# A change to a kernel

A Trainium2 kernel in raw Bass. Each change is traced through the code before it is run; then its result is given, and at the end why.

## The inputs

From the reference program:

~~~python
D_MODEL = 1024
BATCH = 1
SEQ = 1024
DEPTH = 1
POOL_WINDOWS = (2, 4, 8, 16)
POOL_GROUPS = len(POOL_WINDOWS)
POOL_WIDTH = D_MODEL
POOL_GROUP_DIM = POOL_WIDTH // POOL_GROUPS
SSM_EXPAND = 2
SSM_INNER = SSM_EXPAND * D_MODEL
SSM_HEAD_DIM = 64
SSM_HEADS = SSM_INNER // SSM_HEAD_DIM
SSM_GROUPS = 8
SSM_HEADS_PER_GROUP = SSM_HEADS // SSM_GROUPS
SSM_STATE = 128
SSM_CONV = 4
SSM_CHUNK = 128
SSM_CONV_DIM = SSM_INNER + 2 * SSM_GROUPS * SSM_STATE
SSM_NORM_GROUP = SSM_INNER // SSM_GROUPS
N_BRANCHES = 2
SPLITS = (
    POOL_WIDTH,
    POOL_WIDTH + SSM_INNER,
    POOL_WIDTH + SSM_INNER + SSM_CONV_DIM,
    POOL_WIDTH + SSM_INNER + SSM_CONV_DIM + SSM_HEADS,
    POOL_WIDTH + SSM_INNER + SSM_CONV_DIM + SSM_HEADS + D_MODEL,
)
IN_COLS = POOL_WIDTH + SSM_INNER + SSM_CONV_DIM + SSM_HEADS + N_BRANCHES * D_MODEL
PEER_HEADS = 8
PEER_KEYS = 128
PEER_EXPERTS = PEER_KEYS * PEER_KEYS
PEER_QUERY = 256
PEER_HALF = PEER_QUERY // 2
PEER_TOPK = 16
def setup_inputs(seed: int = 0) -> dict:
    key = jax.random.key(seed)
    ks = jax.random.split(key, 20)
    f32 = jnp.float32
    nrm = lambda k, shape, scale: jax.random.normal(k, shape, f32) * scale
    dt0 = jnp.exp(jax.random.uniform(ks[6], (DEPTH, SSM_HEADS), f32)
                  * (math.log(0.1) - math.log(0.001)) + math.log(0.001))
    return {
        "x": nrm(ks[0], (BATCH, SEQ, D_MODEL), 1.0),
        "w_in": nrm(ks[1], (DEPTH, D_MODEL, IN_COLS), D_MODEL ** -0.5),
        "pool_w": nrm(ks[2], (DEPTH, POOL_GROUPS, POOL_GROUP_DIM, POOL_GROUP_DIM), POOL_GROUP_DIM ** -0.5),
        "pool_scale": 1.0 + nrm(ks[3], (DEPTH, POOL_WIDTH), 0.02),
        "conv_w": nrm(ks[4], (DEPTH, SSM_CONV, SSM_CONV_DIM), SSM_CONV ** -0.5),
        "conv_b": nrm(ks[5], (DEPTH, SSM_CONV_DIM), 0.02),
        "dt_bias": dt0 + jnp.log(-jnp.expm1(-dt0)),
        "a_log": jnp.log(jax.random.uniform(ks[7], (DEPTH, SSM_HEADS), f32, 1.0, 16.0)),
        "d_skip": 1.0 + nrm(ks[8], (DEPTH, SSM_HEADS), 0.02),
        "ssm_norm_w": 1.0 + nrm(ks[9], (DEPTH, SSM_INNER), 0.02),
        "ssm_out": nrm(ks[10], (DEPTH, SSM_INNER, D_MODEL), SSM_INNER ** -0.5),
        "w_out": nrm(ks[11], (DEPTH, D_MODEL, D_MODEL), D_MODEL ** -0.5 * DN_BETA),
        "ln1_g": 1.0 + nrm(ks[12], (DEPTH, D_MODEL), 0.02),
        "ln1_b": nrm(ks[13], (DEPTH, D_MODEL), 0.02),
        "w_q": nrm(ks[14], (DEPTH, D_MODEL, PEER_HEADS * PEER_QUERY), D_MODEL ** -0.5),
        "sub_keys": nrm(ks[15], (DEPTH, 2, PEER_KEYS, PEER_HALF), PEER_HALF ** -0.5),
        "expert_u": nrm(ks[16], (DEPTH, PEER_EXPERTS, D_MODEL), D_MODEL ** -0.5),
        "expert_v": nrm(ks[17], (DEPTH, PEER_EXPERTS, D_MODEL), DN_BETA),
        "ln2_g": 1.0 + nrm(ks[18], (DEPTH, D_MODEL), 0.02),
        "ln2_b": nrm(ks[19], (DEPTH, D_MODEL), 0.02),
    }
def setup_inputs(seed=0):
    import zlib
    import numpy as np
    out = dict(_drawn_inputs(seed))
    spreads = {}
    factors = {'pool_scale': 3.237, 'd_skip': 3.517, 'ssm_norm_w': 2.791, 'ln2_g': 2.907, 'ln2_b': 2.842}
    for name, (base, spread) in spreads.items():
        noise = np.random.default_rng([zlib.crc32(name.encode()), seed]).standard_normal(out[name].shape)
        drawn = base * np.exp(spread * noise) if base else spread * noise
        out[name] = __import__('jax').numpy.asarray(drawn.astype(out[name].dtype))
    for name, factor in factors.items():
        out[name] = (out[name] * factor).astype(out[name].dtype)
    return out
~~~

## The kernel

This version passes the check below. Parts that the changes do not touch are left out, as marked.

~~~python
from contextlib import ExitStack
import concourse.bass as bass
from concourse import mybir
ALU = mybir.AluOpType
ACT = mybir.ActivationFunctionType
AX = mybir.AxisListType
F32 = mybir.dt.float32
U32 = mybir.dt.uint32
ds = bass.ds
P = 128
SEQ = 1024
D = 1024
KD = D // P
T = 256
NT = T // P
CHUNK = (1, 1, 2, 2, 2)
NC = len(CHUNK)
TILES = SEQ // P
FIRST = [sum(CHUNK[:c]) for c in range(NC + 1)]
WINDOWS = (2, 4, 8, 16)
HALO = 16
INNER = 2 * D
HEADS = 32
HD = 64
GROUPS = 8
HG = HEADS // GROUPS
GW = HG * HD
TAPS = 4
PH = 8
# ... lines 30 to 36 stand in the diff
LOWEST = -3.4028234663852886e38
RING = 4
AJ = 4
BA, BC, BW, BD = 8 * AJ, 12, 4, 8
BLOCKS = BA + BC + BW + BD
MA, MC, MW, MD = 12, 8, 4, 8
TA, TW, TD = 12, 4, 8
ROWS = 12
DIAGS = 8
LEAD = 28
PAIRED = 800
GROUP = 4
LEAD2 = 7
WIDE = 10
AHEAD = 5
TILE = PH * TOPK
PAIRS = TILES * TILE
WIDTHS = ((128, 28, 16, 42, 24), (40, 6, 6, 12, 12), (88, 16, 10, 34, 32), (124, 26, 16, 40, 38), (128, 28, 16, 42, 42))
EARLY = 24
BEGIN = [EARLY + sum(map(sum, WIDTHS[1:c])) - (0 if c else sum(WIDTHS[0])) for c in range(NC)]
END = EARLY + sum(map(sum, WIDTHS[1:]))
PA, PC, PW, PD = 32, 7, 16, 42
# ... lines 59 to 61 left out
EDGES = (0, ATC, ATW, ATD, ATD + PD, ATD + 2 * PD)
def step(c, off):
    stage = max(n for n in range(5) if EDGES[n] <= max(off, 0))
    length = EDGES[stage + 1] - EDGES[stage]
    return BEGIN[c] + sum(WIDTHS[c][:stage]) + (off - EDGES[stage]) * WIDTHS[c][stage] // length
def position(p):
    c = max(c for c in range(NC) if BEGIN[c] <= p)
    at = p - BEGIN[c]
    for stage, width in enumerate(WIDTHS[c]):
        if at < width:
            return c, EDGES[stage] + at * (EDGES[stage + 1] - EDGES[stage]) // width
        at -= width
# ... lines 74 to 78 left out
CONV = (0, 1, 3, 4)
# ... lines 80 to 100 left out
def where(q):
    tile = q // TILE
    c = max(c for c in range(NC) if FIRST[c] <= tile)
    return c, tile - FIRST[c], q // TOPK - FIRST[c] * PH
# ... lines 105 to 116 left out
def assign_rows():
# ... lines 118 to 127 left out
    at = 0
    for p in range(PAIRED + 1):
        steps = [(0, p)] if p < PAIRED else []
        while at < PAIRED and step_of_v(at) == p:
            steps.append((1, at))
            at += 1
# ... lines 134 to 137 left out
    pairs = []
    for q in range(PAIRED, PAIRS):
        count[on_pe[q]] += 1
        pairs.append((q, on_pe[q], count[on_pe[q]]))
    return on_pe, order, pairs
ON_PE, ORDER, BOTH = assign_rows()
PLACE = {(table, q): n for n, (table, q, _, _) in enumerate(ORDER)}
PE_ORDER = [q for q in range(PAIRS) if ON_PE[q]]
PE_NUMBER = {q: n for n, q in enumerate(PE_ORDER)}
def build(nc, x, xt, wblocks, wdt, poolw, pscale, convw, convb, dtb, alog, dskip, normw,
          ln1g, ln1b, ln2g, ln2b, subkt, eu, ev, euv, out):
    with ExitStack() as ctx:
        def sb(name, shape, dt=F32):
            return ctx.enter_context(nc.sbuf_tensor(name, shape, dt))
# ... lines 152 to 164 left out
        subk = sb("subk", [P, 2, KEYS])
# ... lines 166 to 173 left out
        mask4 = mask[:, :].unsqueeze(1).to_broadcast([P, HG, P])
        iota = sb("iota", [P, NCAND])
# ... lines 176 to 194 left out
        merged = sb("merged", [P, KD, T])
        state = sb("state", [P, INNER])
        lexp = sb("lexp", [P, 2, HG, P])
        gps, asb = (lexp[:, b, :, :].rearrange("p h l -> p (h l)").rearrange("p (a t) -> p a t", a=2) for b in range(2))
        pooled = asb
        mm = sb("mm", [P, 2, HG, P])
        praw = mm[:, :, :, :].rearrange("p b h l -> p (b h l)")[:, 0:2 * (HALO + T)].rearrange("p (a t) -> p a t", a=2)
        scr = sb("scr", [P, 4 * (HALO + T)])
        psa, psb = (scr[:, a * 2 * (HALO + T):(a + 1) * 2 * (HALO + T)].rearrange("p (a t) -> p a t", a=2) for a in range(2))
        xd, xdd = (scr[:, a * 2 * GW:(a + 1) * 2 * GW].rearrange("p (b n) -> p b n", b=2) for a in range(2))
        yt1, yt2 = sb("yt1", [P, GW]), sb("yt2", [P, GW])
        NTH = NT * HEADS
        dtv, dte, dtu, dtl = (yt2[:, a * NTH:(a + 1) * NTH] for a in range(4))
        dt_ = sb("dt_", [P, NTH])
        adt = sb("adt", [P, NTH])
        adtc = sb("adtc", [P, NT, 2 * HG])
        nacum, eacum, dst, cdec = (sb(n, [P, NTH]) for n in ("nacum", "eacum", "dst", "cdec"))
        rms = sb("rms", [P, 4])
        rmsr = sb("rmsr", [P, 4])
        late = sb("late", [P, INNER // P * T])
# ... lines 215 to 233 stand in the diff
        stats, mv = sb("stats", [P, NT, 2, 6]), sb("mv", [P, NT, 2])
        lstd = sb("lstd", [P, NT])
        lrst = sb("lrst", [P, NT])
        idx = [sb(f"idx{b}", [P, UNITS, TOPK], U32) for b in range(2)]
        gate = [sb(f"gate{b}", [P, UNITS, TOPK]) for b in range(2)]
        hdot, hgel, hact = (sb(n, [P, 2, TOPK]) for n in ("hdot", "hgel", "hact"))
        rowbuf = sb("rowbuf", [P, ROWS * D])
        rows = [rowbuf[:, r * D:(r + 1) * D] for r in range(ROWS)]
        both = [ring[r][:, :, :].rearrange("p k n -> p (k n)") for r in range(RING)]
        both += [late[:, 0:2 * D], late[:, 2 * D:4 * D], early[:, :], merged[:, :, :].rearrange("p k t -> p (k t)"), zy[:, :],
                 xT[:, :, :].rearrange("p k t -> p (k t)")]
        both += [rowbuf[:, r * D:(r + 2) * D] for r in range(0, ROWS, 2)]
        BOTHS = len(both)
        acc = [sb(f"acc{b}", [P, D]) for b in range(2)]
        vdiag = sb("vdiag", [P, DIAGS, P])
        pstats, pmv = sb("pstats", [P, 2, 6]), sb("pmv", [P, 2])
        pstd, prst = sb("pstd", [P, 1]), sb("prst", [P, 1])
        const_dma = sem("const_dma")
        const_made = sem("const_made")
        dve_ready = sem("dve_ready")
# ... lines 254 to 286 left out
        BANKS = 2
# ... lines 288 to 290 left out
        def spread(ap, n):
            s = list(ap.shape)
            return ap.unsqueeze(len(s)).to_broadcast(s + [n])
        def heads(table, t, j, gg):
            return table[:, ds(t * HEADS + j * 2 * HG + gg * HG, HG)]
        def weave(slots, front, per_slot=1, after=0, rest=True):
            for n, _ in enumerate(slots):
                if n >= after:
                    for _ in range(per_slot):
                        next(front, None)
            if rest:
                for _ in front:
                    pass
# ... lines 304 to 325 left out
        def groups_before(q):
            return q // TOPK if q < PAIRED else PAIRED // TOPK + (q - PAIRED) // GROUP
        def rows_of_pe(q):
            return sum(ON_PE[:q])
        block = ctx.enter_context(nc.Block())
        @block.sync
        def _(sp):
# ... lines 333 to 339 left out
            def load_constants():
                for dst_, src in ((wdt_s[:, :, :], wdt), (dtb_s[:, :], dtb.to_broadcast([P, HEADS])),
                                  (a_s[:, :], alog.to_broadcast([P, HEADS])), (cw[:, :, :], convw),
                                  (cbias[:, :], convb), (psc[:, :], pscale), (nw[:, :], normw),
                                  (dsk[:, :], dskip.to_broadcast([P, HEADS])), (subk[:, :, :], subkt),
                                  (lng2[:, :], ln2g.to_broadcast([P, D]))):
                    sp.dma_start(dst_, src).then_inc(const_dma, 16)
            def load_xt(c):
                sp.dma_start(xT[:, :, 0:CHUNK[c] * P], xt[:, :, ds(FIRST[c] * P, CHUNK[c] * P)]).then_inc(xt_ready, 16)
            def superchunk(c):
# ... lines 350 to 362 left out
                sp.dma_start(lng1, ln1g.to_broadcast([P, D])).then_inc(xres_ready, 16)
                sp.dma_start(lnb1, ln1b.to_broadcast([P, D])).then_inc(xres_ready, 16)
# ... lines 365 to 378 left out
        def _(pool):
# ... lines 380 to 390 left out
            pool.iota(iota[:, :], pattern=[[1, NCAND]], base=0, channel_multiplier=0,
                      allow_small_or_imprecise_dtypes=True).then_inc(const_made, 1)
            for w in range(4):
                pool.iota(pfix[:, w, :], pattern=[[1, 16]], base=1, channel_multiplier=0,
                          allow_small_or_imprecise_dtypes=True).then_inc(const_made, 1)
            for n, (table, q, _, _) in enumerate(ORDER):
                (c, _, u), k = where(q), q % TOPK
# ... lines 398 to 400 left out
                if n >= ROWS:
                    _, _, by_pe, number_ = ORDER[n - ROWS]
                    pool.wait_ge(row_free_pe if by_pe else row_free, number_)
# ... lines 404 to 406 left out
            for n, (q, _, _) in enumerate(BOTH):
                (c, _, u), k = where(q), q % TOPK
# ... lines 409 to 412 left out
                if n == WIDE:
                    pool.wait_ge(row_free, sum(not by_pe for _, _, by_pe, _ in ORDER))
                    pool.wait_ge(row_free_pe, sum(by_pe for _, _, by_pe, _ in ORDER))
                if n >= BOTHS:
                    _, by_pe, number_ = BOTH[n - BOTHS]
                    pool.wait_ge(row_free_pe if by_pe else row_free, number_)
# ... lines 419 to 422 left out
        def _(pe):
# ... lines 424 to 432 left out
            def channels(c, dst_, w, src):
                tc = CHUNK[c] * P
                for ct in range(2):
                    for k in range(KD):
                        last = pe.matmul(dst_[:, ct * tc:(ct + 1) * tc], w[:, k, ct * P:(ct + 1) * P], src[:, k, 0:tc],
                                         start=(k == 0), stop=(k == KD - 1))
                return last
            def tokens(c, dst_, w, src):
                for t in range(CHUNK[c]):
                    for k in range(KD):
                        last = pe.matmul(dst_[:, t * 256:(t + 1) * 256], src[:, k, t * P:(t + 1) * P], w[:, k, :],
# ... lines 444 to 458 left out
            def scan_scores(c, j, s):
# ... lines 460 to 463 left out
                for h in range(HG):
                    last = pe.matmul(lbank[:, h * P:(h + 1) * P],
                                     adtc[:, t, gg * HG + h:gg * HG + h + 1].to_broadcast([P, P]), upper[:, :],
# ... lines 467 to 506 left out
            at = 0
            def until(p):
                nonlocal at
                while at < PAIRS and step_of_v(at) < p:
                    if ON_PE[at]:
                        sum_row(at)
                    at += 1
# ... lines 514 to 532 left out
            def front_a2(c, j):
                o = place(c, j * PA)
                nt = CHUNK[c]
# ... lines 536 to 540 left out
                for t in range(nt):
# ... lines 542 to 550 left out
                for t in range(nt):
# ... lines 552 to 555 left out
                for t in range(nt):
# ... lines 557 to 564 left out
                for s in range(2 * nt):
                    if s < 2 * nt - 1:
# ... lines 567 to 582 left out
            def front_pair(c, q):
# ... lines 584 to 592 left out
                lo, hi = block_in(c, BA // RING, 3 * q + 1), block_in(c, BA // RING, 3 * q + 2)
                dst_ = bank(c, AJ * MA, 2 * q + 1)
                tc = CHUNK[c] * P
                for ct in range(2):
                    for k in range(2 * KD):
                        last = pe.matmul(dst_[:, ct * tc:(ct + 1) * tc], (lo, hi)[k // KD][:, k % KD, ct * P:(ct + 1) * P],
# ... lines 599 to 629 left out
            def front_d(c):
                def query(i, hh):
                    w = block_in(c, (BA + BC + BW) // RING + i, hh)
                    dst_ = bank(c, AJ * MA + MC + MW + i * 4, hh)
                    channels(c, dst_, w, hT).then_inc(block_done, 1)
                def score(i, hh):
                    emptied(pe, c, AJ * MA + MC + MW + i * 4 + hh + 1)
                    dst_ = turn_bank(c, AJ * TA + TW + i * 4, hh)
                    for t in range(CHUNK[c]):
                        for side in range(2):
                            n = t * 2 + side
                            last = pe.matmul(dst_[:, n * KEYS:(n + 1) * KEYS], qT[:, hh % 2, side, t * P:(t + 1) * P],
                                             subk[:, side, :], start=True, stop=True)
# ... lines 643 to 663 left out
                for p in range(16, PD - 8, 2):
                    until(o(p))
                o = place(c, ATD + PD)
# ... lines 667 to 682 left out
                until(o(PD))
# ... lines 684 to 686 left out
            for c in range(NC):
# ... lines 688 to 705 left out
                front_d(c)
            until(PAIRS + LEAD2)
        @block.scalar
        def _(act):
# ... lines 710 to 715 left out
            def silu_conv(c, j, n):
# ... lines 717 to 725 left out
                src = turned(c, j * TA, CONV[n])
                for ct in range(2):
                    last = act.activation(dst_[:, ct, :], src[:, ct * tc:(ct + 1) * tc], ACT.Silu,
# ... lines 729 to 738 left out
            def raw_conv(c, j, n):
                tc = CHUNK[c] * P
                src = filled(c, j * 8 + n + 3, j * MA + n + 2)[:, 0:2 * tc].rearrange("p (a t) -> p a t", a=2)
                tail = ctail[:, ds(j * 8 + n * 2, 2), :]
                act.copy(craw[:, n % 2, :, 3:3 + tc], src).then_inc(main_free, 1)
# ... lines 744 to 761 left out
            at = 0
            def gelu(q, n):
                b, k = q // TOPK % 2, q % TOPK
# ... lines 765 to 769 left out
            def diagonal(q):
                n, g = PE_NUMBER[q], q // TOPK
# ... lines 772 to 774 left out
                act.activation(vdiag[:, n % DIAGS, :], ident[:, :], ACT.Copy,
                               scale=hact[:, g % 2, q % TOPK:q % TOPK + 1]).then_inc(vdiag_ready, 1)
# ... lines 777 to 782 left out
            def until(p):
                nonlocal at
                for o in range(at, p):
                    g, k = divmod(o - 18, TOPK)
                    if k == 0 and 0 <= g < PAIRED // TOPK - 1:
                        gelu(g * TOPK, TOPK)
                    if o < PAIRED:
                        if 0 <= o + AHEAD - LEAD and ON_PE[o + AHEAD - LEAD]:
                            diagonal(o + AHEAD - LEAD)
                    elif o == PAIRED:
                        gelu(PAIRED - TOPK, TOPK)
                        for q in range(PAIRED + AHEAD - LEAD, PAIRED):
                            if ON_PE[q]:
                                diagonal(q)
                    else:
                        if o % GROUP == 0 and o <= PAIRS:
                            gelu(o - GROUP, GROUP)
                        if PAIRED <= o + 1 - LEAD2 < PAIRS and ON_PE[o + 1 - LEAD2]:
                            diagonal(o + 1 - LEAD2)
                    for t in range(TILES):
                        if o == step_of_v((t + 1) * TILE - 1) + 4:
                            tile_std(t)
                        if o == step_of_v((t + 1) * TILE - 1) + 9:
                            tile_out(t)
                at = max(at, p)
            def front_a1(c, j):
# ... lines 809 to 811 left out
                src = filled(c, j * 8 + 1, j * MA)[:, 0:2 * tc].rearrange("p (a t) -> p a t", a=2)
                tail = ptail[:, ds(j * 2, 2), :]
                act.copy(praw[:, :, HALO:HALO + tc], src).then_inc(main_free, 1)
# ... lines 815 to 818 left out
                src = filled(c, j * 8 + 2, j * MA + 1)[:, 0:2 * tc].rearrange("p (a t) -> p a t", a=2)
                act.activation(gps[:, :, 0:tc], src, ACT.Sigmoid).then_inc(main_free, 1)
# ... lines 821 to 835 left out
            def silu_z(c, j, g):
                nt = CHUNK[c]
                src = filled(c, j * 8 + 7 + g, j * MA + 6 + 3 * g)[:, 0:nt * GW].rearrange("p (t n) -> p t n", t=nt)
                act.activation(zs[:, 0:nt, g * GW:(g + 1) * GW], src, ACT.Silu).then_inc(main_free, 1)
            def front_a2(c, j):
                o = place(c, j * PA)
                nt, tc = CHUNK[c], CHUNK[c] * P
# ... lines 843 to 846 left out
                src = turned(c, j * TA, 2)
                for ct in range(2):
                    last = act.activation(asb[:, ct, 0:tc], src[:, ct * tc:(ct + 1) * tc], ACT.Copy,
# ... lines 850 to 858 left out
                for t in range(nt):
                    act.copy(xtok[:, t, :], turned(c, j * TA, 5 + t)[:, :]).then_inc(turn_free, 1)
                act.copy(btok[:, 0:nt, :], turned(c, j * TA, 7)[:, 0:nt * 256].rearrange("p (t n) -> p t n", t=nt)
                         ).then_inc(turn_free, 1)
                until(o(20))
                for t in range(nt):
# ... lines 865 to 892 left out
            def turned_y(c, j):
                tc = CHUNK[c] * P
                for gg in range(2):
                    src = turned(c, j * TA, 10 + gg)
                    for ct in range(2):
                        k = j * 4 + gg * 2 + ct
                        last = act.activation(yT[:, ds(k, 1), 0:tc], src[:, ct * tc:(ct + 1) * tc].unsqueeze(1), ACT.Copy,
# ... lines 900 to 914 left out
            def front_w(c):
# ... lines 916 to 918 left out
                for t in range(CHUNK[c]):
                    for half in range(2):
                        until(o(3 + 4 * t + half))
                        act.wait_ge(w_made, 2 * (FIRST[c] + t) + half + 1)
                        src = main[mains(c, AJ * MA + MC + 2 * t + half) % BANKS]
                        act.copy(hb[c % 2][:, t, half * 512:(half + 1) * 512], src[:, :]).then_inc(main_free, 1)
# ... lines 925 to 927 left out
                for t in range(CHUNK[c]):
                    until(o((12, 15)[t]))
                    for half in range(2):
                        src = turned(c, AJ * TA, 2 * t + half)[:, :].rearrange("p (k l) -> p k l", k=4)
                        act.copy(hT[:, 4 * half:4 * half + 4, t * P:(t + 1) * P], src).then_inc(turn_free, 1)
            def front_d(c):
                def query(i, hh):
                    tc = CHUNK[c] * P
                    src = filled(c, BA + BC + BW + i * 4 + hh + 1, AJ * MA + MC + MW + i * 4 + hh
                                 )[:, 0:2 * tc].rearrange("p (a t) -> p a t", a=2)
                    act.copy(qT[:, hh % 2, :, 0:tc], src).then_inc(main_free, 1)
                def score(i, hh):
                    n = 2 * CHUNK[c]
                    src = turned(c, AJ * TA + TW + i * 4, hh)[:, 0:n * KEYS].rearrange("p (a n) -> p a n", a=n)
                    act.wait_ge(topk_done, c * PH + i * 4 + hh + 1)
                    act.copy(ssb[:, hh % 2, 0:n, :], src).then_inc(turn_free, 1)
# ... lines 944 to 946 left out
                    act.activation(all_, all_, ACT.Exp).then_inc(sm_exp, 1)
                o = place(c, ATD)
                for part in range(2):
                    until(o(1 + part))
                    if c + 1 < NC:
                        front_dt(c + 1, part)
                query(0, 0)
                until(o(3))
                if c + 1 < NC:
                    front_dt(c + 1, 2)
                score(0, 0)
                until(o(5))
                query(0, 1)
                until(o(7))
                query(0, 2)
                until(o(8))
                score(0, 1)
                until(o(10))
                query(0, 3)
                until(o(12))
# ... lines 967 to 973 stand in the diff
                query(1, 0)
                until(o(-4))
                query(1, 1)
                until(o(-3))
                score(1, 0)
                until(o(-1))
                query(1, 2)
                score(1, 1)
                until(o(2))
                query(1, 3)
                until(o(4))
# ... lines 985 to 991 stand in the diff
            act.sem_inc(turn_free, BANKS)
            act.wait_ge(const_dma, 16 * NCONST)
            act.activation(a_s[:, :], a_s[:, :], ACT.Exp).then_inc(a_made, 1)
            act.wait_ge(dve_ready, 1)
            for c in range(NC):
                for j in range(AJ):
                    front_a1(c, j)
                    front_a2(c, j)
                    front_a3(c, j)
                for q in range(4):
                    front_pair(c, q)
                front_w(c)
                front_d(c)
            until(PAIRS + LEAD2 + 16)
            act.wait_ge(out_done, 16 * (TILES + 1))
        @block.vector
        def _(dve):
            def front_dt(c):
                nt = CHUNK[c]
                nth = nt * HEADS
                v, e, u, l, dt, ad, na, de = (a[:, 0:nth] for a in (dtv, dte, dtu, dtl, dt_, adt, nacum, dst))
                dve.wait_ge(dt_proj, c + 1)
                dve.tensor_tensor(v.rearrange("p (t h) -> p t h", t=nt),
                                  stbank[:, 256:256 + nth].rearrange("p (t h) -> p t h", t=nt),
                                  dtb_s[:, :].unsqueeze(1).to_broadcast([P, nt, HEADS]), ALU.add)
                dve.drain()
                dve.tensor_scalar(u, v, -1.0, None, ALU.mult)
# ... lines 1019 to 1022 left out
                dve.tensor_scalar(u, e, 1.0, None, ALU.add).then_inc(dt_u, 1)
                dve.drain()
                dve.tensor_scalar(dt, u, -1.0, None, ALU.add)
# ... lines 1026 to 1029 left out
                dve.tensor_tensor(e, e, ad, ALU.mult)
# ... lines 1031 to 1033 left out
                dve.tensor_tensor(l, l, e, ALU.add)
                dve.drain()
                dve.scalar_tensor_tensor(out=dt, in0=v, scalar=0.0, in1=l, op0=ALU.max, op1=ALU.add)
                dve.drain()
                dve.tensor_tensor(ad.rearrange("p (t h) -> p t h", t=nt), dt.rearrange("p (t h) -> p t h", t=nt),
                                  a_s[:, :].unsqueeze(1).to_broadcast([P, nt, HEADS]), ALU.mult).then_inc(adt_ready, 1)
                yield
                dve.wait_ge(acum_ready, c + 1)
                dve.tensor_scalar(na, stbank[:, 320:320 + nth], -1.0, None, ALU.mult)
                dve.drain()
                dve.tensor_tensor(de, stbank[:, 384:384 + nth], na, ALU.add).then_inc(dec_in, 1)
                yield
                dve.wait_ge(dec_ready, c + 1)
                dve.tensor_tensor(de, de, dt, ALU.mult)
                dve.drain()
            def pooling(c, j, first):
# ... lines 1050 to 1052 left out
                src, dst_, reach = praw, psa, 1
                for w in range(j + 1):
                    lo = 2 * reach - 1
                    dve.tensor_tensor(dst_[:, :, lo:E], src[:, :, lo:E], src[:, :, lo - reach:E - reach], ALU.add)
                    dve.drain()
                    if w < j:
                        src, dst_, reach = dst_, (psb if dst_ is psa else psa), 2 * reach
                        yield
                start = 0
                if first:
                    start = 16
                    fixed = yt1[:, 0:32].rearrange("p (a t) -> p a t", a=2)
                    dve.tensor_tensor(fixed, dst_[:, :, HALO:HALO + 16],
                                      pfix[:, j, :].unsqueeze(1).to_broadcast([P, 2, 16]), ALU.mult)
                    dve.drain()
                    dve.scalar_tensor_tensor(out=pooled[:, :, 0:16], in0=fixed, scalar=1.0 / WINDOWS[j],
                                             in1=praw[:, :, HALO:HALO + 16], op0=ALU.mult, op1=ALU.subtract)
                dve.scalar_tensor_tensor(out=pooled[:, :, start:tc], in0=dst_[:, :, HALO + start:E], scalar=1.0 / WINDOWS[j],
                                         in1=praw[:, :, HALO + start:E], op0=ALU.mult, op1=ALU.subtract
# ... lines 1072 to 1074 left out
            def convolution(c, j, n):
# ... lines 1076 to 1082 left out
                for k in range(TAPS):
                    for ct in range(2):
                        w = cw[:, ds(j * 8 + n * 2 + ct, 1), k:k + 1].rearrange("p a b -> p (a b)")
                        raw = craw[:, n % 2, ct, k:k + tc]
                        if k == 0:
                            last = dve.tensor_scalar(dst_[:, ct, :], raw, w, None, ALU.mult)
                        else:
                            last = dve.scalar_tensor_tensor(out=dst_[:, ct, :], in0=raw, scalar=w, in1=dst_[:, ct, :],
                                                            op0=ALU.mult, op1=ALU.add)
# ... lines 1092 to 1095 left out
            def merge_pool(c, j):
                unturned(dve, c, j * TA + 3)
                tc = CHUNK[c] * P
                dve.tensor_tensor(merged[:, ds(j * 2, 2), 0:tc], asb[:, :, 0:tc], gps[:, :, 0:tc], ALU.mult)
# ... lines 1100 to 1103 left out
            def scan_pre(c, j, s):
# ... lines 1105 to 1107 left out
                dve.tensor_tensor(xd[:, s % 2, :].rearrange("p (h d) -> p h d", h=HG), xv,
                                  spread(heads(dt_, t, j, gg), HD), ALU.mult)
                dve.tensor_tensor(xdd[:, s % 2, :].rearrange("p (h d) -> p h d", h=HG), xv,
                                  spread(heads(dst, t, j, gg), HD), ALU.mult)
                yield
                emptied(dve, c, j * MA + DECAYS[s] + 1)
                dve.tensor_tensor(mm[:, s % 2, :, :], lexp[:, s % 2, :, :],
                                  cbs[:, s, :].unsqueeze(1).to_broadcast([P, HG, P]), ALU.mult).then_inc(m_done, 1)
                yield
            def scan_post(c, j, s):
# ... lines 1118 to 1122 left out
                dve.tensor_tensor(yt2[:, :].rearrange("p (h d) -> p h d", h=HG), xv,
                                  spread(dsk[:, ds(j * 2 * HG + gg * HG, HG)], HD), ALU.mult)
                st = state[:, ds(j * 2 * GW + gg * GW, GW)]
                dve.wait_ge(y_ready, n + 1)
                dve.tensor_tensor(y3, ybank[:, GW:2 * GW].rearrange("p (h d) -> p h d", h=HG),
                                  spread(heads(eacum, t, j, gg), HD), ALU.mult)
                dve.tensor_tensor(st.rearrange("p (h d) -> p h d", h=HG), st.rearrange("p (h d) -> p h d", h=HG),
                                  spread(heads(cdec, t, j, gg), HD), ALU.mult)
                dve.drain()
                dve.tensor_tensor(yt1[:, :], yt1[:, :], ybank[:, 0:GW], ALU.add).then_inc(y_free, 1)
                dve.wait_ge(st_ready, n + 1)
                dve.tensor_tensor(st, st, stbank[:, 0:GW], ALU.add).then_inc(st_used, 1)
                yield
                dve.drain()
                dve.tensor_tensor(yt1[:, :], yt1[:, :], yt2[:, :], ALU.add)
# ... lines 1138 to 1141 left out
                dve.tensor_tensor(y, yt1[:, :], zs[:, t, gg * GW:(gg + 1) * GW], ALU.mult)
                dve.drain()
                dve.tensor_tensor_reduce(yt2[:, :], y, y, 1.0, 0.0, ALU.mult, ALU.add, rms[:, s:s + 1])
                yield
            def rms_scale(c, j):
                dve.drain()
                steps = 2 * CHUNK[c]
                dve.tensor_scalar(rms[:, 0:steps], rms[:, 0:steps], 1.0 / GW, EPS, ALU.mult, ALU.add).then_inc(rms_in, 1)
# ... lines 1150 to 1162 left out
            def front_pair(c, q):
# ... lines 1164 to 1168 left out
                dve.tensor_tensor(m, m, g, ALU.mult)
                dve.drain()
                dve.tensor_tensor(dst_, dst_, m, ALU.add).then_inc(pair_merged, 1)
                yield
            def front_w(c):
                for t in range(CHUNK[c]):
# ... lines 1175 to 1178 left out
                    dve.scalar_tensor_tensor(out=h, in0=xres[:, t, :], scalar=ALPHA, in1=h, op0=ALU.mult, op1=ALU.add)
# ... lines 1180 to 1183 left out
                    dve.drain()
                    dve.bn_aggr(mv[:, t, :], stats[:, t, :, :])
                    dve.drain()
                    dve.tensor_scalar(lstd[:, t:t + 1], mv[:, t, 1:2], EPS, None, ALU.add).then_inc(ln1_var, 1)
                    yield
                    dve.wait_ge(ln1_std, FIRST[c] + t + 1)
                    dve.reciprocal(lrst[:, t:t + 1], lstd[:, t:t + 1])
                    dve.drain()
                    dve.tensor_scalar(h, h, mv[:, t, 0:1], lrst[:, t:t + 1], ALU.subtract, ALU.mult)
                    dve.drain()
                    yield
                    dve.tensor_tensor(h, h, lng1, ALU.mult)
                    dve.drain()
                    yield
                    dve.tensor_tensor(h, h, lnb1, ALU.add).then_inc(h_ready, 1)
                    if t == CHUNK[c] - 1:
                        dve.drain()
                    yield
            def side_topk(c, i, hh):
                nt = CHUNK[c]
# ... lines 1204 to 1221 stand in the diff
                dve.drain()
                dve.tensor_copy(tf[:, 0:n_u, :, :], tmi[:, 0:n_u, :, :])
# ... lines 1224 to 1274 stand in the diff
                dve.drain()
                dve.reciprocal(sums, sums)
                dve.drain()
                for t in range(nt):
                    to = ds(t * PH + i * 4, 4)
                    last = dve.tensor_copy(idx[c % 2][:, to, :], self_[:, t:n_u:nt, :])
                    dve.tensor_tensor(gate[c % 2][:, to, :], bex[:, t:n_u:nt, :],
                                      spread(sums.rearrange("p (h t) -> p h t", t=nt)[:, :, t], TOPK), ALU.mult)
                last.then_inc(idx_ready, 1)
                dve.drain()
                yield
            def front_d(c, i):
                for hh in range(4):
                    yield from side_topk(c, i, hh)
                yield from candidates(c)
                yield from choose(c, i)
            def dot(p):
                g, k = divmod(p, TOPK)
                c, t, _ = where(p)
                r, ready, landed = row(0, p)
                dve.wait_ge(ready, landed)
                last = dve.tensor_tensor_reduce(r, r, hb[c % 2][:, t, :], 1.0, 0.0, ALU.mult, ALU.add, hdot[:, g % 2, k:k + 1])
                last.then_inc(dot_done if p >= PAIRED else row_free, 1)
            def weights(q, n):
                g, k = divmod(q, TOPK)
                b = g % 2
                c, _, u = where(q)
                dve.wait_ge(gelu_ready, groups_before(q) + 1)
                dve.tensor_tensor(hact[:, b:b + 1, k:k + n], hgel[:, b:b + 1, k:k + n],
                                  gate[c % 2][:, ds(u, 1), k:k + n], ALU.mult).then_inc(hact_ready, 1)
            summed = weighed = 0
            def sum_row(q):
                nonlocal summed, weighed
                g, k = divmod(q, TOPK)
# ... lines 1309 to 1316 left out
                dve.scalar_tensor_tensor(out=a, in0=r, scalar=hact[:, g % 2, k:k + 1],
                                         in1=a, op0=ALU.mult, op1=ALU.add).then_inc(row_free, 1)
                summed = number(1, q)
            def start_tile(t):
                c, at, _ = where(t * TILE)
                h = hb[c % 2][:, at, :]
                dve.wait_ge(out_done, max(t, 1) * 16)
                dve.tensor_scalar(acc[t % 2][:, :], h, ALPHA, None, ALU.mult)
                dve.drain()
            def finish_tile(t):
# ... lines 1327 to 1329 left out
                for half in range(2):
                    o = a[:, half * 512:(half + 1) * 512]
                    last = dve.tensor_tensor(o, o, vbank[half][:, :], ALU.add)
# ... lines 1333 to 1340 left out
                dve.tensor_scalar(pstd[:, :], pmv[:, 1:2], EPS, None, ALU.add).then_inc(ln2_var, 1)
# ... lines 1342 to 1347 left out
                dve.tensor_scalar(a, a, pmv[:, 0:1], prst[:, :], ALU.subtract, ALU.mult)
                yield
                dve.drain()
                dve.tensor_tensor(a, a, lng2[:, :], ALU.mult)
                yield
                dve.drain()
                dve.tensor_tensor(a, a, lnb2[:, :], ALU.add).then_inc(out_ready, 1)
                yield
            finishing = iter(())
            def pair(p):
                nonlocal finishing, due
                g, k = divmod(p - LEAD + AHEAD + 1, TOPK)
                if k == 0 and 0 <= g < PAIRED // TOPK - 1:
                    weights(g * TOPK, TOPK)
# ... lines 1362 to 1365 left out
                while due < PAIRS and step_of_v(due) == p:
                    if due == PAIRED - TOPK:
                        weights(due, TOPK)
# ... lines 1369 to 1379 left out
            at = step(0, 0)
            def until(p):
                nonlocal at
                for o in range(at, p):
                    pair(o)
                at = max(at, p)
            def weave(p, front, steps):
                nonlocal at
                start, done = at, 0
                for o in range(start, p):
                    pair(o)
                    while done * (p - start) < (o + 1 - start) * steps:
                        next(front, None)
                        done += 1
                at = max(at, p)
                for _ in front:
                    pass
# ... lines 1397 to 1410 left out
            for w in range(4):
                dve.tensor_scalar(pfix[:, w, :], pfix[:, w, :], float(WINDOWS[w]), None, ALU.mult)
            dve.wait_ge(const_dma, 16 * NCONST)
            dve.wait_ge(a_made, 1)
            dve.tensor_scalar(a_s[:, :], a_s[:, :], -1.0, None, ALU.mult).then_inc(dve_ready, 1)
            dve.drain()
            for c in range(NC):
                for j in range(AJ):
                    o = place(c, j * PA)
                    until(o(4))
                    if c == 0:
                        weave(o(10), pooling(c, j, True), 4)
                        if j == 0:
                            for _ in front_dt(0):
                                pass
                        for n in range(4):
                            weave(o(11 + n), convolution(c, j, n), 1)
                    else:
                        weave(o(8 if c < FILL else 12), pooling(c, j, False), 4)
                        if c < FILL:
                            for n in range(4):
                                weave(o((9, 12, 15, 18)[n]), convolution(c, j, n), 1)
                    until(o(16))
                    weave(o(18), merge_pool(c, j), 1)
                    until(o(20))
                    weave(o(32), scan(c, j), 8 * CHUNK[c] + 2)
                o = place(c, ATC)
                for q in range(4):
                    until(o(q * PC + PC - 1))
                    weave(o(q * PC + PC), front_pair(c, q), 1)
                o = place(c, ATW)
                until(o(5))
                weave(o(16), front_w(c), 5 * CHUNK[c])
                o = place(c, ATD)
# ... lines 1445 to 1452 stand in the diff
_OUT = (1, SEQ, D)
def kernel(**inputs):
    import numpy as np
    import concourse.bacc as bacc
    from concourse.bass_utils import run_bass_kernel_spmd
    a = {k: np.asarray(v) for k, v in inputs.items()}
    w_in = a["w_in"][0]
    at = {"pool": 0, "z": D, "x": D + INNER, "B": D + 2 * INNER, "C": D + 2 * INNER + D,
          "dt": 2 * D + INNER * 2 + D, "gp": 2 * D + INNER * 2 + D + HEADS, "gs": 3 * D + INNER * 2 + D + HEADS}
    def blk(w, col):
        return w[:, col:col + 256].reshape(KD, P, 256).transpose(1, 0, 2).reshape(P, KD * 256)
    blocks = []
    for j in range(AJ):
        blocks += [blk(w_in, at["pool"] + 256 * j), blk(w_in, at["gp"] + 256 * j), blk(w_in, at["x"] + 512 * j),
                   blk(w_in, at["x"] + 512 * j + 256), blk(w_in, at["B"] + 256 * j), blk(w_in, at["C"] + 256 * j),
                   blk(w_in, at["z"] + 512 * j), blk(w_in, at["z"] + 512 * j + 256)]
    so = a["ssm_out"][0]
    for q in range(4):
        blocks += [blk(w_in, at["gs"] + 256 * q), blk(so[0:D], 256 * q), blk(so[D:], 256 * q)]
    blocks += [blk(a["w_out"][0], 256 * n) for n in range(4)]
# ... lines 1473 to 1481 left out
    arrays = {
# ... lines 1483 to 1485 left out
        "wdt": w_in[:, at["dt"]:at["dt"] + HEADS].reshape(KD, P, HEADS).transpose(1, 0, 2),
# ... lines 1487 to 1499 left out
    args = [nc.dram_tensor(k, v.shape, mybir.dt.from_np(v.dtype), kind="ExternalInput").ap() for k, v in arrays.items()]
# ... lines 1501 to 1504 left out
~~~

## The check

Each version is built for the chip and then run in the instruction-level simulator with its race detector on. The run must end, and the outputs must be finite and agree with the reference within bounds. A version can fail by a data race, a semaphore race, a deadlock, NaN or inf, wrong values, a read of memory that it has not written, or a refusal by the build. The simulator fills memory that was never written with NaN and refuses most reads of bytes that still belong to an earlier tile.

## Change 1, to the kernel above

~~~diff
--- before.py
+++ after.py
@@ -30,7 +30,10 @@
 KEYS = 128
 TOPK = 16
 UNITS = NT * PH
-NCAND = sum(TOPK // (i + 1) for i in range(TOPK))
+CANDIDATES = ((1, 0, 0, 8), (1, 1, 0, 4), (0, 0, 2, 6), (0, 1, 2, 2),
+              (1, 0, 8, 8), (1, 1, 4, 4), (0, 0, 8, 8), (0, 1, 4, 4), (1, 2, 2, 3), (0, 2, 3, 2), (1, 3, 3, 1))
+FIRST_CAND = sum(n for _, _, _, n in CANDIDATES[:4])
+NCAND = sum(n for _, _, _, n in CANDIDATES)
 ALPHA = 2.0 ** 0.25
 EPS = 1e-5
 NEG = -1e30
@@ -215,19 +218,20 @@
         yT = late[:, :].rearrange("p (k t) -> p k t", k=INNER // P)
         qT = late[:, 0:1024].rearrange("p (b s t) -> p b s t", b=2, s=2)
         ssb = late[:, 1024:2048].rearrange("p (b r n) -> p b r n", b=2, r=4)
-        sel1 = late[:, 2048:2048 + TOPK * NCAND].rearrange("p (k n) -> p k n", k=TOPK)
-        snext = late[:, 2848:2848 + KEYS]
+        picked = late[:, 2048:2048 + TOPK * NCAND]
+        snext = late[:, 3608:3608 + 2 * KEYS].rearrange("p (s n) -> p s n", s=2)
         bm = late[:, 2976:2976 + 128].rearrange("p (u k) -> p u k", u=8)
         posf = late[:, 3104:3104 + 128].rearrange("p (u k) -> p u k", u=8)
         self_ = late[:, 3232:3232 + 128].rearrange("p (u k) -> p u k", u=8)
         bex = late[:, 3360:3360 + 128].rearrange("p (u k) -> p u k", u=8)
         bsum = late[:, 3488:3488 + 8]
-        cnext = late[:, 3496:3496 + NCAND]
+        cnext = late[:, 3496:3496 + 2 * NCAND].rearrange("p (s n) -> p s n", s=2)
         mflat = merged[:, :, :].rearrange("p k t -> p (k t)")
         tm = mflat[:, 0:256].rearrange("p (u s k) -> p u s k", u=8, s=2)
         tf = mflat[:, 256:512].rearrange("p (u s k) -> p u s k", u=8, s=2)
-        cand = mflat[:, 512:512 + 8 * NCAND].rearrange("p (u n) -> p u n", u=8)
-        candi = mflat[:, 912:912 + 8 * NCAND].rearrange("p (u n) -> p u n", u=8)
+        chosen = mflat[:, 0:512].rearrange("p (x u s k) -> p x u s k", x=2, u=8, s=2)
+        pairs = mflat[:, 512:512 + 16 * NCAND].rearrange("p (x u n) -> p x u n", x=2, u=8)
+        cand, candi = pairs[:, 0, :, :], pairs[:, 1, :, :]
         tmi = sb("tmi", [P, 8, 2, TOPK], U32)
         pos = sb("pos", [P, 8, TOPK], U32)
         hb = [sb(f"hb{b}", [P, NT, D]) for b in range(2)]
@@ -967,7 +971,7 @@
                 score(0, 2)
                 until(o(15))
                 score(0, 3)
-                until(o(26))
+                until(o(35))
                 exps(0)
                 o = place(c, ATD + PD)
                 until(o(-6))
@@ -985,7 +989,7 @@
                 score(1, 2)
                 until(o(8))
                 score(1, 3)
-                until(o(24))
+                until(o(33))
                 exps(1)
             act.dma_start(lnb2[:, :], ln2b.to_broadcast([P, D])).then_inc(out_done, 16)
             act.sem_inc(main_free, BANKS)
@@ -1204,18 +1208,22 @@
                 unturned(dve, c, AJ * TA + TW + i * 4 + hh + 1)
                 dve.memset(bsum, 0.0)
                 for t in range(nt):
+                    u = hh * nt + t
+                    s = [ssb[:, hh % 2, t * 2 + side, :] for side in range(2)]
                     for side in range(2):
-                        u = hh * nt + t
-                        s = ssb[:, hh % 2, t * 2 + side, :]
-                        dve.max(tm[:, u, side, 0:8], s)
-                        dve.drain()
-                        dve.max_index(tmi[:, u, side, 0:8], tm[:, u, side, 0:8], s)
-                        dve.match_replace(snext, tm[:, u, side, 0:8], s, LOWEST)
-                        dve.drain()
-                        dve.max(tm[:, u, side, 8:16], snext)
-                        dve.drain()
-                        last = dve.max_index(tmi[:, u, side, 8:16], tm[:, u, side, 8:16], snext)
-                        yield
+                        dve.max(tm[:, u, side, 0:8], s[side])
+                    dve.drain()
+                    for side in range(2):
+                        dve.max_index(tmi[:, u, side, 0:8], tm[:, u, side, 0:8], s[side])
+                        dve.match_replace(snext[:, side, :], tm[:, u, side, 0:8], s[side], LOWEST)
+                    dve.drain()
+                    yield
+                    for side in range(2):
+                        dve.max(tm[:, u, side, 8:16], snext[:, side, :])
+                    dve.drain()
+                    for side in range(2):
+                        last = dve.max_index(tmi[:, u, side, 8:16], tm[:, u, side, 8:16], snext[:, side, :])
+                    yield
                 last.then_inc(topk_done, 1)
             def candidates(c):
                 n_u = 4 * CHUNK[c]
@@ -1224,51 +1232,57 @@
                 dve.drain()
                 dve.tensor_scalar(tf[:, 0:n_u, 0, :], tf[:, 0:n_u, 0, :], float(KEYS), None, ALU.mult)
                 dve.drain()
-                for src, dst_ in ((tm[:, 0:n_u, :, :], cand[:, 0:n_u, :]), (tf[:, 0:n_u, :, :], candi[:, 0:n_u, :])):
-                    at = 0
-                    for a in range(5):
-                        n = TOPK // (a + 1)
-                        dve.tensor_tensor(dst_[:, :, at:at + n], src[:, :, 1, 0:n],
-                                          src[:, :, 0, a:a + 1].to_broadcast([P, n_u, n]), ALU.add)
-                        at += n
-                    for a in range(5, 8):
-                        dve.tensor_tensor(dst_[:, :, at:at + 2], src[:, :, 1, 0:2],
-                                          src[:, :, 0, a:a + 1].to_broadcast([P, n_u, 2]), ALU.add)
-                        at += 2
-                    dve.tensor_tensor(dst_[:, :, at:at + 8], src[:, :, 0, 8:16],
-                                      src[:, :, 1, 0:1].to_broadcast([P, n_u, 8]), ALU.add)
+                src, dst_ = chosen[:, :, 0:n_u, :, :], pairs[:, :, 0:n_u, :]
+                at = 0
+                for along, fixed, lo, n in CANDIDATES:
+                    other = src[:, :, :, 1 - along, fixed:fixed + 1].to_broadcast([P, 2, n_u, n])
+                    dve.tensor_tensor(dst_[:, :, :, at:at + n], src[:, :, :, along, lo:lo + n], other, ALU.add)
+                    at += n
+                    if at == FIRST_CAND:
+                        yield
+                dve.drain()
+                yield
+                for u in range(0, n_u, 2):
+                    for a in range(2):
+                        dve.max(bm[:, u + a, 0:8], cand[:, u + a, :])
+                    dve.drain()
+                    for a in range(2):
+                        dve.max_index(pos[:, u + a, 0:8], bm[:, u + a, 0:8], cand[:, u + a, :])
+                        dve.match_replace(cnext[:, a, :], bm[:, u + a, 0:8], cand[:, u + a, :], LOWEST)
+                    dve.drain()
+                    for a in range(2):
+                        dve.max(bm[:, u + a, 8:16], cnext[:, a, :])
+                    dve.drain()
+                    for a in range(2):
+                        dve.max_index(pos[:, u + a, 8:16], bm[:, u + a, 8:16], cnext[:, a, :])
                     yield
-                dve.drain()
-                for u in range(n_u):
-                    s = cand[:, u, :]
-                    dve.max(bm[:, u, 0:8], s)
-                    dve.drain()
-                    dve.max_index(pos[:, u, 0:8], bm[:, u, 0:8], s)
-                    dve.match_replace(cnext, bm[:, u, 0:8], s, LOWEST)
-                    dve.drain()
-                    dve.max(bm[:, u, 8:16], cnext)
-                    dve.drain()
-                    dve.max_index(pos[:, u, 8:16], bm[:, u, 8:16], cnext)
-                    if u % 2:
-                        yield
                 dve.drain()
                 dve.tensor_copy(posf[:, 0:n_u, :], pos[:, 0:n_u, :])
                 dve.tensor_tensor(bex[:, 0:n_u, :], bm[:, 0:n_u, :], bm[:, 0:n_u, 0:1].to_broadcast([P, n_u, TOPK]),
                                   ALU.subtract).then_inc(sm_in, 1)
                 dve.drain()
                 yield
+            def pick(u, units, k, n):
+                shape = [P, units, 8, n]
+                wide = picked[:, 0:units * 8 * n].rearrange("p (u k n) -> p u k n", u=units, k=8)
+                number_ = iota[:, 0:n].unsqueeze(1).unsqueeze(1).to_broadcast(shape)
+                at_ = posf[:, u:u + units, k:k + 8].unsqueeze(3).to_broadcast(shape)
+                expert = candi[:, u:u + units, 0:n].unsqueeze(2).to_broadcast(shape)
+                dve.tensor_tensor(wide, number_, at_, ALU.is_equal)
+                dve.drain()
+                dve.tensor_tensor(wide, wide, expert, ALU.mult)
+                dve.drain()
+                dve.tensor_reduce(self_[:, u:u + units, k:k + 8], wide, AX.X, ALU.add)
+                dve.drain()
             def choose(c, i):
                 nt = CHUNK[c]
                 n_u = 4 * nt
-                for u in range(n_u):
-                    for k in range(TOPK):
-                        dve.scalar_tensor_tensor(out=sel1[:, k, :], in0=iota[:, :], scalar=posf[:, u, k:k + 1],
-                                                 in1=candi[:, u, :], op0=ALU.is_equal, op1=ALU.mult,
-                                                 accum_out=self_[:, u, k:k + 1])
-                        if k == 7:
-                            yield
-                    dve.drain()
+                for u in range(0, n_u, 4):
+                    pick(u, 4, 0, FIRST_CAND)
                     yield
+                    for a in range(u, u + 4, 2):
+                        pick(a, 2, 8, NCAND)
+                        yield
                 dve.wait_ge(sm_exp, c * 2 + i + 1)
                 sums = bsum[:, 0:n_u]
                 dve.tensor_reduce(sums, bex[:, 0:n_u, :], AX.X, ALU.add)
@@ -1445,8 +1459,8 @@
                 if c + 1 < NC:
                     weave(o(5), front_dt(c + 1), 5)
                 until(o(5))
-                weave(o(PD), front_d(c, 0), 18 * CHUNK[c] + 4)
-                weave(o(2 * PD), front_d(c, 1), 18 * CHUNK[c] + 4)
+                weave(o(PD), front_d(c, 0), 13 * CHUNK[c] + 4)
+                weave(o(2 * PD), front_d(c, 1), 13 * CHUNK[c] + 4)
             until(PAIRS + LEAD2)
             for _ in finishing:
                 pass
~~~

### Trace

1. The hunks in order.
 - Constants: `CANDIDATES` (11 tuples), `FIRST_CAND`, and `NCAND` computed from them.
 - Layout: `picked` at `late[2048:...]`, `snext` moved to 3608 with two halves, `cnext` doubled at 3496, and views `chosen` and `pairs` over `merged`.
 - ScalarE: `exps(0)` moves from `o(26)` to `o(35)`, `exps(1)` from `o(24)` to `o(33)`.
 - `side_topk`: both sides advance together, with fewer drains.
 - `candidates`: one add covers values and indices together; units are searched two at a time.
 - `choose`: `pick` does equal, multiply and reduce instead of `accum_out`.
 - Step counts: `18 * CHUNK[c] + 4` becomes `13 * CHUNK[c] + 4`.

2. Constants. The old `NCAND` is 16+8+5+4+3+2+2+2+8 = 50. The new one is 8+4+6+2 = 20, then 8+4+8+4 = 24, then 3+2+1 = 6: again 50, with `FIRST_CAND` = 20. With a as the side 0 rank and b as the side 1 rank, the first four tuples give a=0 b0..7, a=1 b0..3, b=0 a2..7 and b=1 a2..3. Those are exactly the 20 pairs with (a+1)(b+1) ≤ 8. The rest give a=0 b8..15, a=1 b4..7, b=0 a8..15, b=1 a4..7, a=2 b2..4, b=2 a3..4 and a=b=3. Every pair with product ≤ 16 appears once.

3. Could a top-8 position be ≥ 20, which `pick(u, 4, 0, FIRST_CAND)` would turn into expert 0? A pair with product > 8 has at least eight other pairs that are no smaller, so it is not among the eight largest, exact ties aside. Fp32 addition keeps that weak order. Ranks 9 to 16 use all 50.

4. Layout of `late` (16*256 = 4096 wide). `picked` covers 2048..2848, `bm` 2976..3104, `posf` to 3232, `self_` to 3360, `bex` to 3488, `bsum` to 3496, `cnext` 3496..3596, `snext` 3608..3864. Nothing overlaps. `qT` and `ssb` end at 2048. In `merged`, `chosen` is 2*8*2*16 = 512, so x=0 is `tm` and x=1 is `tf`. `pairs` is 512..1312, with x stride 400, so `candi` stays at 912.

5. `snext` now lies on `yT` rows k=14 and 15. Can PE still be reading them? `front_pair` on PE loops k over `2 * KD` = 16 rows in each accumulation, so rows 14 and 15 are read by the same groups as row 11, where `snext` lay before. VectorE consumes the last group's result in its own `front_pair` and then the later `front_w` before `front_d`. ScalarE next writes row 14 in `turned_y(c+1, 3)`, which needs scan results VectorE makes after its last `snext` read. The pool queue's use of `late[:, 2 * D:4 * D]` has its waits in lines left out, but that buffer already covered `posf`, `self_` and `bex`, all read later than `snext`.

6. `side_topk` hazards. Two `dve.max` write separate `tm` rows, then a drain. `max_index` and `match_replace` read them and write `tmi` and `snext[:, side, :]`, then a drain before `dve.max(..., snext[:, side, :])`, and another before the last `max_index`. For t=1, `snext` is rewritten only after a fresh max and drain, which closes the write-after-read. `last` carries `topk_done`; every read of `ssb` precedes two drains before it, so ScalarE's refill is safe.

7. `candidates`. Shapes are [P, 2, n_u, n] on all operands; `other` is [P, 2, n_u, 1] broadcast. With n_u=4 the x step (256) does not merge with u, leaving three free dims. The Trainium skill's page on DVE scalar operands and state describes the tensor-tensor layout as three 3-D patterns, and the SBUF page takes partitions separately through the active channel count. So three free dims fit. The output (steps 400, 50, 1) fits too. The add yields value sums for x=0 and 128*row + column for x=1, since `tf` side 0 was scaled and drained. `at` runs 8, 12, 18, 20: one yield. In the unit loop n_u is 4 or 8, hence even; `cnext[:, a, :]` is rewritten only after a drain following its last reader.

8. `pick`. Sizes: 4*8*20 = 640 and 2*8*50 = 800, both within `picked`. Operands again have three free dims: iota (0, 0, 1), `posf` (16, 1, 0), `candi` (50, 0, 1). All 50 `candi` values are written, so multiplying by zero stays finite. Drains separate equal, multiply and reduce, and a final drain covers the reuse of `wide`. The reduce is fp32 with one nonzero term below 16384, which is exact. `self_` ranks 0..7 and 8..15 are both filled for every unit.

9. Yields. `side_topk` gives 8nt, `candidates` 2+2nt+1, `choose` 3nt+1: total 13nt+4, matching the weave. `sm_in` falls in call 10nt+3, the `sm_exp` wait in call 13nt+4.

10. Can ScalarE at `o(35)` and VectorE deadlock? ScalarE must not need row work beyond where VectorE stops for `sm_exp`, and VectorE must reach `sm_in` without row work ScalarE has not served. Positions within the stage, as (`sm_in`, ScalarE boundary, `sm_exp`):
 - c=0: width 42, N=37, 17 steps: 31, 35, 39. Second half, width 24: 16, 18, 22.
 - c=1: N=11: 8, 10, 11. Second half: 8, 9, 11.
 - c=2: N=30, 30 steps: 26, 28, 33. Second half: 23, 25, 30.
 - c=3: 30, 33, 38. Second half: 27, 29, 36.
 - c=4: 32, 35, 40. Second half: 30, 33, 40.
 
 In each, `sm_in` comes before the boundary and `sm_exp` after it. `query(1, 0)` at offset 36 still follows `exps(0)`.

11. `topk_done` against `score`. The slower spread puts (1, hh=1), call 8 of 30 at c=4, at position 9, while ScalarE stops in `score(1, 3)` at 8. VectorE needs `gelu_ready` only for work ScalarE did four positions earlier (`weights` at 16g+22, `gelu` at 16g+18), so it proceeds. The tighter `GROUP` regime starts at 800; `END` = 24+76+180+244+256 = 780, so no front overlaps it.

12. `sm_in` is attached to the write of `bex`, and VectorE does not touch `bex` again until `sm_exp`. The waits inside `exps` are left out and unchanged by the diff. No `sel1` use remains in the printed lines.

13. Weighing. No printed line gives a fault. The riskiest new access is the [P, 2, n_u, n] add with its three free dims, closed by the 3-D layout; next is the ScalarE move, closed by the positions in step 10. The forecast is that the version should pass, with leftover doubt on operand limits in the builder and on hidden waits.

Verdict before the run: it passes the check (chance of passing: 86 in 100).

### Result

The version passed the check. It also gave the right result on a Trainium2 chip.

## Why change 1 passed

A near version deadlocked:

~~~text
DeadlockException: Deadlock detected!
simulate(): machine quiescent with 13 timeline(s) still parked — deadlock:
  Core 0: DVE waits for ACT, ACT waits for DVE.
  Core 0: DVE is stuck at I-28312 (TensorTensor, kernel.py:1317): gelu_ready (Sem184) is 44 and must be >= 45. ACT I-20262 (Activation, kernel.py:773) would add 1, but comes 2 instructions after I-20260, where ACT is stuck; 61 more instructions would add to it.
  Core 0: ACT is stuck at I-20260 (Activation, kernel.py:951): sm_in (Sem147) is 8 and must be >= 9. DVE I-28334 (TensorTensor, kernel.py:1261) would add 1, but comes 22 instructions after I-28312, where DVE is stuck; 1 more instruction would add 
~~~

From that version to this one:

~~~diff
--- before.py
+++ after.py
@@ -972,5 +972,5 @@
                 until(o(15))
                 score(0, 3)
-                until(o(26))
+                until(o(35))
                 exps(0)
                 o = place(c, ATD + PD)
@@ -990,5 +990,5 @@
                 until(o(8))
                 score(1, 3)
-                until(o(24))
+                until(o(33))
                 exps(1)
             act.dma_start(lnb2[:, :], ln2b.to_broadcast([P, D])).then_inc(out_done, 16)
~~~

The easiest break is the meeting of `exps` on ScalarE with `sm_in` on VectorE. The code's rule: VectorE must reach the `sm_in` write without a `gelu_ready` that ScalarE issues only after `exps`.

The near version shows it. `sm_in` at 8 needing 9 is c=4, i=0. There `BEGIN[4]` is 524 and the stage starts at 696. `until(o(26))` stops before position 722, while `gelu(704, 16)` belongs to `o` = 722. `weights(704, 16)` falls at p = 726 and needs `gelu_ready` 45; the message shows 44. `sm_in` is in call 23 of 30, spread from 701 to 738, which lands at 728, after 726. Each engine waits for the other.

`until(o(35))` runs ScalarE to 731, past 722, so 45 arrives, VectorE passes 726 and 728, and the `sm_exp` wait comes only at 736.

The old kernel was protected by its count: call 23 of `18 * CHUNK[c] + 4` = 40 falls at 721, before 726. Fewer total steps with `sm_in` in the same call 23 moved that write later. For `exps(1)` at `o(24)` the same count at c=4 gives ScalarE 762 and `sm_in` 768, with `weights` at 758 and 774, so the printed gelu waits show no cycle there (not run alone).

The trace in hindsight. The forecast was right. Step 10 decided it: recounted, its c=4 figures of 32, 35 and 40 stand, as do the other chunks' figures. It set the safe order but did not test the old `o(26)`. Step 11 supplies the link, `weights` at 16g+22 and `gelu` at 16g+18, which for g = 44 are the 726 and 722 above.

Step 5 rested partly on the pool queue's left-out waits, and step 12 left the waits inside `exps` open. The pass in the simulator and the right result on the chip settle the builder's acceptance of the three-free-dimension adds and give no sign of trouble from those waits.

To carry over. When a change alters how many generator steps are woven over a fixed stretch, recompute for each chunk where the producing step lands, and check that the partner engine's blocking point lies after every increment that the producer needs on the way there.
